# A change to a kernel

A Trainium2 kernel in raw Bass. Each change is traced through the code before it is run; then its result is given, and at the end why.

## The inputs

From the reference program:

~~~python
D_MODEL = 1024
BATCH = 1
SEQ = 512
DEPTH = 2
MEM_LEN = 256
D_FF = 2816
CONV_CH = 256
CONV_W = 31
SC_CH = 256
SC_W = 3
N_HEADS = 8
HEAD_DIM = 64
ATT_W = N_HEADS * HEAD_DIM
IDX_HEADS = 4
IDX_DIM = 64
TOPK_MAX = 256
Q_BLOCK = 128
ROPE_THETA = 10000.0
XA_HEADS = 4
XA_DIM = D_MODEL // XA_HEADS
MIX_W = CONV_CH + SC_CH + ATT_W
SPLIT_SIZES = (CONV_CH, CONV_CH,
               SC_CH, SC_CH, SC_CH,
               ATT_W, ATT_W, ATT_W,
               IDX_HEADS * IDX_DIM, IDX_DIM, IDX_HEADS)
N_IN = sum(SPLIT_SIZES)
SPLIT_POINTS = tuple(int(v) for v in np.cumsum(SPLIT_SIZES)[:-1])
IDX_SCALE = (IDX_HEADS ** -0.5) * (IDX_DIM ** -0.5)
RET_HEADS = 4
RET_QK_DIM = 64
RET_V_DIM = 128
RET_CHUNK = 128
DIFF_HEADS = 4
DIFF_HEAD_DIM = 64
DIFF_V_DIM = 2 * DIFF_HEAD_DIM
FFN_HIDDEN = ((int(math.ceil(8 * D_MODEL / 3)) + 255) // 256) * 256
NORM_EPS = 1e-6
RET_Q_W = RET_HEADS * RET_QK_DIM
RET_V_W = RET_HEADS * RET_V_DIM
DIFF_V_W = DIFF_HEADS * DIFF_V_DIM
def setup_inputs(seed=0):
    out = dict(first_inputs(seed))
    for name, value in second_inputs(seed + 1).items():
        if name != "x":
            out[name + "_2"] = value
    return out
def setup_inputs(seed=0):
    import zlib
    import numpy as np
    out = dict(_drawn_inputs(seed))
    spreads = {}
    factors = {'ffn1_norm': 3.291,
     'conf_ln_g': 4.903,
     'conf_ln_b': 4.841,
     'xa_norm': 8.0,
     'mem_norm': 8.0,
     'ffn2_norm': 5.337,
     'final_norm': 3.314,
     'ret_norm_2': 17.005,
     'diff_norm_2': 12.894,
     'ffn_norm_2': 2.979,
     'final_norm_2': 8.119}
    for name, (base, spread) in spreads.items():
        noise = np.random.default_rng([zlib.crc32(name.encode()), seed]).standard_normal(out[name].shape)
        drawn = base * np.exp(spread * noise) if base else spread * noise
        out[name] = __import__('jax').numpy.asarray(drawn.astype(out[name].dtype))
    for name, factor in factors.items():
        out[name] = (out[name] * factor).astype(out[name].dtype)
    return out
~~~

## The kernel

This version passes the check below. Parts that the changes do not touch are left out, as marked.

~~~python
import math
from contextlib import ExitStack, contextmanager
import numpy as np
import concourse.bass as bass
from concourse import mybir
F32 = mybir.dt.float32
F32R = mybir.dt.float32r
I32 = mybir.dt.int32
ACT = mybir.ActivationFunctionType
ALU = mybir.AluOpType
AX_X = mybir.AxisListType.X
P = 128
S = 512
D = 1024
F = 2816
KT = D // P
NQ = S // P
MEM = 256
RING = 4
CH = KT * P
BIG = 1e30
TAKEN = -3e38
EPS = 1e-6
LN_EPS = 1e-5
TAPS, SC_TAPS = 31, 3
TOPK = 128
ROUNDS = TOPK // 8
PAD, SC_PAD = TAPS - 1, SC_TAPS - 1
MADE, ADDED = 2 * TAPS, 2 * TAPS - 2
LOG_GAMMA = [math.log(1.0 - 2.0 ** (-5 - h)) for h in range(4)]
SLOPE = [2.0 ** (-8.0 * (h + 1) / 4) for h in range(4)]
LAM_INIT = [0.8 - 0.6 * math.exp(-0.3 * m) for m in range(2)]
TWO_PI = (6.28125, 0.0019350051879882812, 2 * math.pi - 6.28125 - 0.0019350051879882812)
ROUND = 1.5 * 2 ** 23
C_ID, C_ONE, C_ROT, C_DIST, C_NEG, C_DEC, C_BIG, C_INV = 0, 128, 256, 384, 896, 1408, 1920, 2048
C_N = C_INV + 1
G_FFN1, G_FINAL, G_MIX, G_XA, G_MEM, G_FFN2, G_ATTN2, G_FINAL2, G_FFNN2 = 0, 16, 24, 40, 56, 72, 88, 104, 112
G_DW, G_DWB = 128, 252
G_JOINT = 280
G_LNG, G_LNB, G_SC, G_RET, G_DIF = 256, 260, 264, 276, 278
G_N = 3 * P
# ... lines 42 to 45 left out
C_AV, C_AG, C_BG, C_CG, C_BH, C_Q, C_K, C_V = 3, 5, 7, 9, 11, 13, 17, 21
IN2 = [12, 16, 20, 21, 13, 17, 22, 23, 14, 18, 0, 2, 15, 19, 4, 5, 1, 3, 6, 7, 8, 9, 10, 11]
D_Q, D_K, D_V = [0, 4, 8, 12], [1, 5, 9, 13], [2, 6]
R_Q, R_K, R_V, R_G = [10, 16], [11, 17], [14, 18], 20
VALUES2 = [c + e for c in D_V + R_V for e in range(2)]
ITEM0 = 4
R_SLOTS = [12, 13, 14, 15, 18, 19, 20, 21]
R_HEADS = {16: (0, 1), 22: (2, 3)}
R_BACK = {20: (0, 1)}
F_GROUPS = [(0, 8), (8, 8), (16, 6)]
F_TILES = F // P
N_FFN = 2 * F_TILES + KT * len(F_GROUPS)
O_MIX = N_FFN
O_OUT = O_MIX + len(IN1)
O_WQ = O_OUT + 8
O_KV = O_WQ + 8
O_WO = O_KV + 16
# ... lines 63 to 68 left out
FREE = -1
L2_AT = [2 * N_L1, 2 * N_L1 + N_L2]
assert all((n + c) % RING < 3 for n in L2_AT for c in D_V + R_V)
LAG = 3
ROPES, SCORES1, TRANS1, PV1, PVMM1 = 11, 32, 48, 12, 8
TAP_STEPS = range(7, 24)
def taps_at(c):
    n = len(TAP_STEPS)
    return range((c - TAP_STEPS[0]) * MADE // n, (c - TAP_STEPS[0] + 1) * MADE // n) if c in TAP_STEPS else range(0)
ROUNDS_AT = [0] * 3 + [2, 2, 1, 3, 3, 4, 3, 3, 3] + [2] * 9 + [2, 1, 1]
LATE_ROUNDS = [0, 1, 1]
assert sum(ROUNDS_AT) + sum(LATE_ROUNDS) == 3 * ROUNDS
def rounds_before(p):
    return sum(ROUNDS_AT[:p])
WTILES = [0, 128, 384, 768]
def constants():
    c = np.zeros((P, C_N), np.float32)
    p = np.arange(P)[:, None]
    m = np.arange(S)[None, :]
    c[:, C_ID:C_ID + P] = np.eye(P)
    for j in range(P):
        c[j + 32 if j % 64 < 32 else j - 32, C_ROT + j] = -1.0 if j % 64 < 32 else 1.0
    dist = 384 + p - m
    c[:, C_DIST:C_DIST + S] = dist
    c[:, C_NEG:C_NEG + S] = np.where(dist >= 0, 0.0, -BIG)
    c[:, C_DEC:C_DEC + S] = np.where(m - p >= 0, m - p, 1e9)
    c[:, C_BIG:C_BIG + P] = np.where(np.arange(P)[None, :] <= p, 0.0, BIG)
    inv = (10000.0 ** (-np.arange(0, 64, 2) / 64)).astype(np.float32)
    c[:, C_INV] = inv[np.arange(P) % 32]
    c[:, C_ONE:C_ONE + P] = 1.0
    return c
class At:
    def __init__(self, base, i=0):
        self.base, self.i = base, i
        self.slot, self.no, self.turn = base % RING, base + 4 * i, base // RING + i
    def plus(self, c):
        return At(self.base + c, self.i)
def swapped(n, c):
    return c if (n - c % 2) % RING < 3 else c ^ 1
class Chain:
    def __init__(self, sem):
        self.sem, self.base, self.k = sem, 0, 0
    def done(self, eng, ins):
        ins.then_inc(self.sem, 1)
        self.k += 1
        eng.wait_ge(self.sem, self.base + self.k)
    @contextmanager
    def loop(self, eng, start, end, per):
        base, k = self.base, self.k
        with eng.Fori(start, end) as i:
            self.base = base + (i - start) * per
            yield i
            assert self.k == k + per, f"per should be {self.k - k}"
        self.base, self.k = base, k + per * (end - start)
def two_blocks(nc, A, out):
    ctx = ExitStack()
    with ctx:
        def sb(name, shape, dt=F32):
            return ctx.enter_context(nc.sbuf_tensor(name, shape, dt))
        def sem(name):
            return ctx.enter_context(nc.semaphore(name))
# ... lines 130 to 138 left out
        with ExitStack() as operands:
            u_hi, u_lo, h_hi, h_lo = (
                operands.enter_context(nc.sbuf_tensor(n, [P, KT * S], F32R)) for n in ("u_hi", "u_lo", "h_hi", "h_lo"))
        spare = sb("spare", [P, 4 * KT * S])
        U_HI, U_LO, H_HI = 0, KT, 2 * KT
        bank = [ctx.enter_context(nc.psum_tensor(f"bank{i}", [P, S], F32)) for i in range(8)]
        def from_slot(n):
            return [bank[(n + i) % RING] for i in range(RING)] + bank[RING:]
        def two_slots(w, p, k):
            slots = slice(p.slot, p.slot + 2) if p.slot < 3 else slice(0, RING, 3)
            return w[:, slots, k * P:(k + 1) * P]
        def block_at(p, t, banks=None):
            o = banks[t // 2] if banks else bank[(p.slot + t // 2) % RING]
            return o[:, t % 2 * 2 * P:t % 2 * 2 * P + 2 * P]
        def view(at, n):
            return mem[:, at:at + n]
        def tile(t, k, n=1):
            if isinstance(k, int):
                return t[:, k * S:(k + n) * S]
            return t[:, bass.ds(k * S, n * S)]
        def col(k):
            return par[:, k:k + 1] if isinstance(k, int) else par[:, bass.ds(k, 1)]
        def f32(ap):
            return ap.bitcast(F32)
# ... lines 163 to 165 left out
        y_buf = [view(13572, S), view(14084, S)]
        square, diag = y_buf
        rope_t = view(14596, S)
        sumsq = rope_t
        conv = [view(15108, S), view(15620, S)]
        gate_t, tanh_t, up_t = view(0, S), view(S, S), view(2 * S, S)
        pair_s = [[tile(spare, U_HI + 2 * b + i) for i in range(2)] for b in range(4)]
        px = [tile(spare, U_HI + 4 + i)[:, 0:MEM] for i in range(4)]
        q_t, k_t, v_t = view(0, 2048), view(2048, 2048), view(4096, 2048)
        work = [view(6144 + WTILES[t], P * (t + 1)) for t in range(NQ)]
        pt = [[view(7424 + 1664 * i, 2048) for i in range(2)],
              [spare[:, U_LO * S + 1664 * i:U_LO * S + 1664 * i + 2048] for i in range(2)]]
        q_idx = [view(7424 + S * h, S) for h in range(2)]
        a_pad = [view(9472 + (PAD + S) * i, PAD + S) for i in range(2)]
        k_idx = view(10556, S)
        tap_t = [tile(spare, H_HI + 6 + i) for i in (0, 1, KT, KT + 1)]
        rot_c, rot_s, rstd_2 = (tile(spare, H_HI + i) for i in (4, 5, KT + 4))
        relu_t = [view(8448 + S * i, S) for i in range(2)]
        c_pad = [view(11520 + (SC_PAD + S) * i, SC_PAD + S) for i in range(2)]
        b_gate = [view(12548 + S * i, S) for i in range(2)]
        yb_t = [view(10752, S), b_gate[0]]
        qx = view(0, 4096)
        km, vm = view(4096, 2048), view(6144, 2048)
        mem_in = view(8192, 2048)
        ptx = [view(10240 + 1024 * i, 1024) for i in range(2)]
        dq_t, dk_t, dv_t = view(0, 1024), view(1024, 1024), view(2048, 2048)
# ... lines 192 to 213 left out
        var, inv = small[:, 24:28], small[:, 28:32]
# ... lines 215 to 224 left out
        D_BANK = ((4, 5), (0, 1))
        V_BANK = (7, 4)
        R_BANK = (6, 5)
        I_BANK = (4, 5, 6, 7)
        S_BANK, T_BANK = (4, 5, 3), (6, 7)
# ... lines 230 to 234 left out
        rounded = sem("rounded")
        split = sem("split")
        tiles = sem("tiles")
        taken = sem("taken")
        u_rounded, u_ready = sem("u_rounded"), sem("u_ready")
        sq_sum = sem("sq_sum")
        stat_mm, stat_var, stat_inv, stat_diag, stat_bc, rstd_set = (
            sem(n) for n in ("stat_mm", "stat_var", "stat_inv", "stat_diag", "stat_bc", "rstd_set"))
        x_set, x_tr = sem("x_set"), sem("x_tr")
        par_tr, par_set, tab_set, pool_set = sem("par_tr"), sem("par_set"), sem("tab_set"), sem("pool_set")
        tab_sin = sem("tab_sin")
        f_tanh, f_prod, f_rounded, f_ready = sem("f_tanh"), sem("f_prod"), sem("f_rounded"), sem("f_ready")
        rot_mm, roped = sem("rot_mm"), sem("roped")
        k_low = sem("k_low")
        wi_tr, wi_set = sem("wi_tr"), sem("wi_set")
        idx_mm, idx_relu, idx_add = sem("idx_mm"), sem("idx_relu"), sem("idx_add")
        pads, a_tanh, a_glu = sem("pads"), sem("a_tanh"), sem("a_glu")
        tap_made, tap_added = sem("tap_made"), sem("tap_added")
        y_made, y_rounded, y_ready = sem("y_made"), sem("y_rounded"), sem("y_ready")
        v_mm, v_set = sem("v_mm"), sem("v_set")
        ln_mean, ln_cent, ln_sq, ln_mm, ln_v, ln_i, ln_d, ln_bc, ln_y, ln_z, ln_t = (
            sem(n) for n in ("ln_mean", "ln_cent", "ln_sq", "ln_mm", "ln_v", "ln_i", "ln_d", "ln_bc", "ln_y", "ln_z", "ln_t"))
        masked = sem("masked")
        s_mm, s_min, p_exp, p_norm, t_mm, t_set, pv_mm = (
            sem(n) for n in ("s_mm", "s_min", "p_exp", "p_norm", "t_mm", "t_set", "pv_mm"))
# ... lines 260 to 269 left out
        W = {n: A[n].rearrange("l (k p) n -> l p k n", p=P) for n in (
# ... lines 271 to 274 left out
        def _(sp_e):
            def load(p, w, l, k0, kn, c, width=P):
                sp_e.wait_ge(split, p.no + 1)
                dst = raw[:, p.slot, 0:kn * P].rearrange("p (k n) -> p k n", n=P)[:, :, 0:width]
                cols = slice(c, c + width) if isinstance(c, int) else bass.ds(c, width)
                sp_e.dma_start(dst, w[l, :, k0:k0 + kn, cols]).then_inc(raw_in[p.slot], 16)
            def load_ffn(n, l, gate, up, down, ahead=0):
                for f0, fn in F_GROUPS:
                    with sp_e.Fori(0 if f0 else ahead, fn // 2) as i:
                        for j in range(4):
                            load(At(n + j, i), W[up if j % 2 else gate], l, 0, KT, (i * 2 + (f0 + j // 2)) * P)
                    n = n + 2 * fn
                    with sp_e.Fori(0, 2) as i:
                        for j in range(4):
                            load(At(n + j, i), W[down], l, f0, fn, (i * 4 + j) * P)
                    n = n + 8
            def load_plain(n, l, name, chunks, first=0, values=False):
                with sp_e.Fori(0, chunks // 4) as i:
                    for j in range(4):
                        load(At(n + j, i), W[name], l, 0, KT, (i * 4 + (first + (swapped(n + j, j) if values else j))) * P)
# ... lines 295 to 319 left out
            for l in range(2):
                n = L1_AT[l]
                load_ffn(n, l, "ffn1_w_gate", "ffn1_w_up", "ffn1_w_down", ahead=1 - l)
                for c in range(N_IN1):
                    first, width = IN1[c if c < C_V else C_V + swapped(n + O_MIX + c, c - C_V)]
                    load(At(n + O_MIX + c), W["w_in"], l, 0, KT, first, width)
                    if c == 9:
                        sp_e.wait_ge(roped, ROPES * l + 1)
                        sp_e.dma_start(k_idx[64:P, :], k_idx[0:64, :]).then_inc(k_low, 16)
                load_plain(n + O_OUT, l, "w_out", 8)
# ... lines 330 to 348 left out
        def _(pe):
            mm = nc.tensor.matmul
            def chunk(p, rhs_hi, rhs_lo, kn=KT, last=None, n=S, ks=None, order=None, to=None, after=None):
                order = order or range(kn)
                ks = ks or order
# ... lines 354 to 371 left out
            def stat(q):
                pe.wait_ge(sq_sum, 8 * q)
                for t in range(NQ):
                    ins = mm(bank[7][:, t:t + 1], sumsq[:, t * P:(t + 1) * P], one, start=True, stop=True)
                if q == 8:
                    for t in range(NQ):
                        ins = mm(bank[7][:, NQ + t:NQ + t + 1], j_sum[:, t * P:(t + 1) * P], one, start=True, stop=True)
                ins.then_inc(stat_mm, 1)
            def spread(q):
                pe.wait_ge(stat_diag, q + 1)
                mm(bank[7][:, :], ones, diag, start=True, stop=True).then_inc(stat_bc, 1)
            def first_two(p, q, j, **kw):
                last = (u_ready, 8 * q + 8)
                if j == 0:
                    pe.wait_ge(u_ready, 8 * q + 6)
                chunk(p, u_hi, u_lo, last=last if j == 0 else None)
                if j == 0 and q and q != 8:
                    stat(q)
                if j == 1 and q and q != 8:
                    spread(q)
            def result_transpose(k):
                pe.wait_ge(z_rounded, k + 1)
                if k >= 2:
                    pe.wait_ge(x_set, 16 + k - 1)
                for t in range(NQ):
                    ins = nc.tensor.transpose(bank[4 + k % 2][:, t * P:(t + 1) * P], z_in[:, k * S + t * P:k * S + (t + 1) * P], ident)
                ins.then_inc(x_tr, 1)
# ... lines 399 to 432 left out
            def plain(at, chunks, hi, lo, n=S, last=None):
                if last is not None:
                    pe.wait_ge(last[0], last[1] - 2)
                    for j in range(4):
                        chunk(At(at + j), hi, lo, n=n, last=last if j == 0 else None)
                with pe.Fori(0 if last is None else 1, chunks // 4) as i:
                    for j in range(4):
                        chunk(At(at + j, i), hi, lo, n=n)
            def rotate(r0, r, n, src, rows=P):
                pe.wait_ge(taken, n + RING + 1)
                if r >= 2:
                    pe.wait_ge(roped, r0 + r - 1)
                mm(bank[R_BANK[r % 2]][0:rows, :], rot[0:rows, 0:rows], src[0:rows, :], start=True, stop=True).then_inc(rot_mm, 1)
            def transposes(e, src, blocks, to, width=P):
                for j in range(blocks):
                    ins = nc.tensor.transpose(bank[to][:, j * P:(j + 1) * P], src[:, j * P:(j + 1) * P], ident)
                ins.then_inc(e, 1)
            def values(p, hi, lo, blocks, outs, last, n=S, after=None):
# ... lines 451 to 456 left out
                for t, o in zip(blocks, outs):
# ... lines 458 to 464 left out
                    elif t == 1:
                        ins.then_inc(v_mm, 1)
            def values_half(n, c, hi, lo, to=None, after=None):
                p, blocks = At(n - c % 2), (2, 3) if c % 2 else (0, 1)
                values(p, hi, lo, blocks, [block_at(p, t, to) for t in blocks], NQ - 1, after=after)
# ... lines 470 to 480 left out
            for l in range(2):
                L = L1_AT[l]
# ... lines 483 to 485 left out
                for c in range(N_IN1):
# ... lines 487 to 489 left out
                        chunk(At(n0 + c), u_hi, u_lo)
                    else:
                        values_half(n0 + c, c - C_V, u_hi, u_lo)
                    p = c - 1
                    if p == 1:
                        rotate(r0, 0, n0, y_buf[0], 64)
                        for t in range(NQ):
                            ins = nc.tensor.transpose(bank[7][:, 4 * t:4 * t + 4], y_buf[0][64:68, t * P:(t + 1) * P],
                                                      const[64:68, C_ID + 64:C_ID + 68])
                        ins.then_inc(wi_tr, 1)
                    if 1 <= p < 3:
                        rotate(r0, p, n0 + p, y_buf[p % 2])
                    if C_Q <= p < C_V:
                        rotate(r0, 3 + p - C_Q, n0 + p, y_buf[p % 2])
                    if p == 3:
                        pe.wait_ge(roped, r0 + 3)
                        pe.wait_ge(k_low, 16 * (l + 1))
                    if 3 <= p < 6:
                        for i in range(4 * p - 12, 4 * p - 8):
                            t, h = 1 + i // 4, i % 4
                            rows = slice(64 * (h % 2), 64 * (h % 2) + 64)
                            if i >= 4:
                                pe.wait_ge(idx_relu, 12 * l + i - 3)
                            mm(bank[I_BANK[i % 4]][:, 0:P * (t + 1)], q_idx[h // 2][rows, t * P:(t + 1) * P],
                               k_idx[rows, 0:P * (t + 1)], start=True, stop=True).then_inc(idx_mm, 1)
                s0, t0 = SCORES1 * l, TRANS1 * l
                pe.wait_ge(roped, r0 + ROPES)
                pe.wait_ge(taken, n0 + N_IN1 + RING)
                pe.wait_ge(v_set, 10 * l + 6)
                def pv_pair(c):
                    pe.wait_ge(t_set, t0 + 8 * c + 8)
                    if c:
                        pe.wait_ge(o_ready, PV1 * l + c)
                    for j in range(NQ):
                        for e in range(2):
                            at = j * S + 64 * (2 * c + e)
                            ins = mm(turned[2][64 * e:64 * e + 64, j * P:S], v_t[:, at:at + 64],
                                     pt[c % 2][e][:, j * S:j * 3 * P + S], start=j == 0, stop=j == NQ - 1)
                    ins.then_inc(pv_mm, 1)
# ... lines 529 to 584 left out
                s0, t0 = SCORES1 * l + 16, TRANS1 * l + 32
                pe.wait_ge(taken, n0 + 8 + RING)
                pe.wait_ge(v_set, 10 * l + 10)
                for i in range(16 + LAG + 2):
# ... lines 589 to 614 left out
            for l in range(2):
                L = L2_AT[l]
# ... lines 617 to 620 left out
                def free_bank(c):
                    if c < 12:
                        return None
                    if c in (R_V[0] + 2, R_V[1] + 2):
                        pe.wait_ge(v_set, v0 + 8 + 3 * R_V.index(c - 2))
                        return FREE
                    return L + (c - 4 if c < 14 else c - 2)
                def blocks_of(c):
                    pe.wait_ge(taken, L + c + RING + 1)
                def d_scores(i):
                    h, t = divmod(i, NQ)
                    if t == 0:
                        blocks_of(D_K[h])
                    if i:
                        pe.wait_ge(s_min, s0 + i)
                    at = h % 2 * S
                    for j in range(2):
                        rows = slice(64 * j, 64 * j + 64)
                        ins = mm(bank[4 + j][:, 0:P * (t + 1)], dq_t[rows, at + t * P:at + (t + 1) * P],
                                 dk_t[rows, at:at + P * (t + 1)], start=True, stop=True)
                    ins.then_inc(s_mm, 1)
                def d_transposes(i):
                    pe.wait_ge(p_norm, s0 + i + 1)
                    if i:
                        pe.wait_ge(t_set, t0 + i)
                    if i == 0:
                        blocks_of(4)
                    if i >= 6 and i % 4 == 2:
                        pe.wait_ge(o_ready, o0 + (i - 6) // 4 + 1)
                    transposes(t_mm, d_s[i % 4][0], i % 4 + 1, 6)
# ... lines 651 to 664 left out
                def d_back(h):
                    pe.wait_ge(d_scaled, 4 * l + h + 1)
                    pe.wait_ge(t_set, t0 + min(4 * h + 6, 16))
                    transposes(d_tr, d_z, NQ, 6)
# ... lines 669 to 681 left out
                def r_values(h):
                    e, x_ = divmod(h, 2)
                    pe.wait_ge(r_dec, 8 * l + 4 * e + 4)
                    blocks_of(R_V[e] + 1)
                    pe.wait_ge(v_set, v0 + 6 + 3 * (e + 1))
                    for t in range(NQ):
                        for j in range(t + 1):
                            ins = mm(r_bank[x_][:, t * P:(t + 1) * P], sd[x_][j][:, (t - j) * P:(t - j + 1) * P],
                                     rv_t[:, j * S + h * P:j * S + (h + 1) * P], start=j == 0, stop=j == t)
                    ins.then_inc(rpv_mm, 1)
                def r_back(h):
                    pe.wait_ge(r_scaled, 4 * l + h + 1)
                    pe.wait_ge(s_min, s0 + 16)
                    if h >= 2:
                        pe.wait_ge(r_out, 4 * l + h - 1)
                    transposes(r_tr, r_z[h % 2], NQ, 4 + h % 2)
# ... lines 698 to 733 left out
                def some(c, ks):
                    chunk(At(n0 + c), h_hi, h_lo, ks=ks, order=order)
# ... lines 736 to 759 left out
        def _(act):
            a = nc.scalar.activation
            chain = Chain(chain_a)
            def round_weights(p, ahead=RING):
                act.wait_ge(raw_in[p.slot], (p.turn + (1 + ahead // 4)) * 16)
                if ahead:
                    act.wait_ge(tiles, p.no + 1)
                a(w_hi[:, p.slot, :], raw[:, p.slot, :], ACT.Copy).then_inc(rounded, 1)
            def finish(q, k, gain):
                a(tile(u_hi, k), tile(x, k), ACT.Copy, scale=col(gain)).then_inc(u_rounded, 1)
            def keep_rstd(q):
                act.wait_ge(stat_bc, q + 1)
                a(rstd[:, :], bank[7][:, :], ACT.Copy).then_inc(rstd_set, 1)
            def step(p, more=True):
                if more:
                    round_weights(p)
            def ffn(n, q, f, gain, more=True, joint=False):
                for g, (f0, fn) in enumerate(F_GROUPS):
                    def pair(p, f_at, h_at):
                        step(p)
                        act.wait_ge(taken, p.no + RING + 1)
                        a(tanh_t, gate_t, ACT.Tanh, scale=0.5).then_inc(f_tanh, 1)
                        step(p.plus(1))
                        act.wait_ge(f_prod, F_TILES * f + f_at + 1)
                        a(tile(h_hi, h_at), gate_t, ACT.Copy).then_inc(f_rounded, 1)
# ... lines 785 to 799 left out
                    def down(p, k, more):
                        step(p, more)
                        if end:
                            act.wait_ge(taken, p.no + RING + 1)
                            finish(q + 1, k, gain + k)
                        if end and joint:
                            a(tile(j_sq, k), tile(x, k), ACT.Square, scale=col(G_FINAL + k)).then_inc(j_squared, 1)
# ... lines 807 to 816 left out
            def plain_finish(n, q, gain):
                with act.Fori(0, 2) as i:
                    for j in range(4):
                        step(At(n + j, i))
                        act.wait_ge(taken, At(n + j, i).no + RING + 1)
                        finish(q, i * 4 + j, i * 4 + (gain + j))
            def values_stored(v0, n, c, dst, scales, to=None, more=True):
                p = At(n - c % 2)
                if c % 2:
                    act.wait_ge(tiles, p.no + 2)
                else:
                    act.wait_ge(v_mm, v0 + c // 2 + 1)
                for t in (2,) if c % 2 else (0, 1):
                    at = t * S + c // 2 * 2 * P
                    a(dst[:, at:at + 2 * P], block_at(p, t, to), ACT.Copy, scale=scales[:, t:t + 1]).then_inc(v_set, 1)
                if c % 2 and more:
                    step(p)
                    step(p.plus(1))
# ... lines 835 to 854 left out
            for l in range(2):
                L = L1_AT[l]
# ... lines 857 to 859 left out
                for c in range(N_IN1):
                    if c < C_V:
                        step(At(n0 + c))
                    if c == 1:
                        keep_rstd(q)
                    p = c - 1
                    if 3 <= p < 6:
                        for i in range(4 * p - 12, 4 * p - 8):
                            act.wait_ge(idx_mm, 12 * l + i + 1)
                            if i >= 2:
                                act.wait_ge(idx_add, 12 * l + i - 1)
                            n = P * (i // 4 + 2)
                            a(relu_t[i % 2][:, 0:n], bank[I_BANK[i % 4]][:, 0:n], ACT.Relu).then_inc(idx_relu, 1)
                    if c in (C_AG, C_AG + 1):
                        act.wait_ge(taken, n0 + c + RING + 1)
                        a(y_buf[c % 2], y_buf[c % 2], ACT.Tanh, scale=0.5).then_inc(a_tanh, 1)
                    for n in taps_at(c):
                        i, j = n % 2, n // 2
                        if n < 2:
                            act.wait_ge(a_glu, 4 * l + i + 1)
                        if n >= 6:
                            act.wait_ge(tap_added, ADDED * l + n - 5)
                        w, src = col(G_DW + 2 * (TAPS * l + j) + i), a_pad[i][:, j:j + S]
                        if j == 0:
                            ins = a(conv[i], src, ACT.Identity, scale=w, bias=col(G_DWB + 2 * l + i))
                        else:
# ... lines 886 to 890 left out
                for i in range(16 + LAG + 3):
# ... lines 892 to 915 left out
                    if i in (10, 11):
# ... lines 917 to 920 left out
                        act.wait_ge(ln_z, 2 * l + c + 1)
                        a(y_buf[c], conv[c], ACT.Tanh, scale=0.5).then_inc(ln_t, 1)
                    if i in (12, 13):
                        c = i - 12
# ... lines 925 to 975 left out
            for l in range(2):
                L = L2_AT[l]
# ... lines 978 to 981 left out
                def decays(e):
                    if e:
                        act.wait_ge(r_dec, 8 * l + 4)
                    for x_ in range(2):
                        a(decay_t[x_], const[:, C_DEC:C_DEC + S], ACT.Exp, scale=LOG_GAMMA[2 * e + x_]).then_inc(dec_set, 1)
                def squares(src, junk, sums, e):
                    for t in range(NQ):
                        ins = a(junk[:, t * P:(t + 1) * P], src[:, t * P:(t + 1) * P], ACT.Square, accum_out=sums[:, t:t + 1])
                    ins.then_inc(e, 1)
                def scale_tokens(dst, src, by, e):
                    for t in range(NQ):
                        ins = a(dst[:, t * P:(t + 1) * P], src[:, t * P:(t + 1) * P], ACT.Copy, scale=by[:, t:t + 1])
                    ins.then_inc(e, 1)
                def d_copy(i):
                    act.wait_ge(t_mm, t0 + i + 1)
                    if i >= 4:
                        act.wait_ge(pv_mm, pv0 + i - 3)
                    a(d_pt[i % 4], bank[6][:, 0:P * (i % 4 + 1)], ACT.Copy).then_inc(t_set, 1)
                def d_exp(i):
                    act.wait_ge(s_min, s0 + i + 1)
                    for j in range(2):
                        p_ = d_s[i % 4][j]
                        ins = a(p_, p_, ACT.Exp, bias=neg_max[2 * (i % 4) + j], scale=-1.0, accum_out=row_sum[2 * (i % 4) + j])
                    ins.then_inc(p_exp, 1)
                def r_scale(h):
                    act.wait_ge(r_inv_set, 2 * l + h // 2 + 1)
                    scale_tokens(r_z[h % 2], turned[2 + h % 2], r_var[:, 4 * h:4 * h + 4], r_scaled)
                def r_copy(h):
                    act.wait_ge(r_tr, 4 * l + h + 1)
                    a(z_t[h], bank[4 + h % 2][:, :], ACT.Copy, scale=col(G_RET + l)).then_inc(r_out, 1)
                def r_round(h):
                    act.wait_ge(r_gated, 4 * l + h + 1)
                    a(tile(h_hi, h), z_t[h], ACT.Copy).then_inc(r_rounded, 1)
# ... lines 1015 to 1073 left out
            for t in range(2):
                yt = y_out[:, t * D:(t + 1) * D]
                a(yt, yt, ACT.Copy, scale=inv[:, t:t + 1]).then_inc(y_scaled[t], 1)
        @block.vector
        def _(v):
            tt, ts, stt = nc.vector.tensor_tensor, nc.vector.tensor_scalar, nc.vector.scalar_tensor_tensor
            chain = Chain(chain_v)
            def rest_of_weights(p, ahead=RING):
                v.wait_ge(rounded, p.no + ahead + 1)
                tt(w_lo[:, p.slot, :], raw[:, p.slot, :], f32(w_hi[:, p.slot, :]), ALU.subtract).then_inc(split, 1)
            def rest(dst_hi, dst_lo, src, scale, e):
                stt(dst_lo, src, scale, f32(dst_hi), ALU.mult, ALU.subtract).then_inc(e, 1)
            def scaled(dst, p, factor=1.0, src=None):
                v.wait_ge(tiles, p.no + 1)
                stt(dst, (src or bank[p.slot])[:, :], factor, rstd[:, :], ALU.mult, ALU.mult).then_inc(taken, 1)
            def values_taken(v0, n, c, dst, scales, to=None, more=True):
                p, at = At(n - 1), 3 * S + c // 2 * 2 * P
                v.wait_ge(tiles, p.no + 2)
                v.wait_ge(v_set, v0 + c // 2 * 3 + 3)
                ts(dst[:, at:at + 2 * P], block_at(p, 3, to), scales[:, 3:4], None, ALU.mult).then_inc(taken, 2)
                if more:
                    rest_of_weights(p)
                    rest_of_weights(p.plus(1))
            def make_diag(values, to, e):
                for t in range(NQ):
                    ins = ts(to[:, t * P:(t + 1) * P], ident, values[:, t:t + 1], None, ALU.mult)
                ins.then_inc(e, 1)
# ... lines 1101 to 1115 left out
            def finish(q, k, gain):
                v.wait_ge(u_rounded, k + 8 * q + 1)
                rest(tile(u_hi, k), tile(u_lo, k), tile(x, k), col(gain), u_ready)
            def residual(p, k, factor):
                v.wait_ge(tiles, p.no + 1)
                stt(tile(x, k), bank[p.slot][:, :], factor, tile(x, k), ALU.mult, ALU.add).then_inc(taken, 1)
            def result(k):
                v.wait_ge(x_tr, 8 + k + 1)
                nc.vector.tensor_copy(y_out.rearrange("p (t d) -> p t d", t=NQ)[:, :, k * P:(k + 1) * P],
                                      bank[4 + k % 2][:, :].rearrange("p (t n) -> p t n", n=P)).then_inc(x_set, 1)
            def ffn(n, q, f, gain, factor, more=True):
                for g, (f0, fn) in enumerate(F_GROUPS):
                    def gate(p, f_at):
                        if f_at is not None:
                            v.wait_ge(f_ready, F_TILES * f + (f_at - 1) + 1)
                        v.wait_ge(tiles, p.no + 1)
                        tt(gate_t, bank[p.slot][:, :], rstd[:, :], ALU.mult).then_inc(taken, 1)
                    def up(p, f_at, h_at):
                        v.wait_ge(tiles, p.no + 1)
                        tt(up_t, bank[p.slot][:, :], rstd[:, :], ALU.mult).then_inc(taken, 1)
                        v.wait_ge(f_tanh, F_TILES * f + f_at + 1)
                        chain.done(v, stt(gate_t, tanh_t, 1.0, gate_t, ALU.add, ALU.mult))
                        tt(gate_t, gate_t, up_t, ALU.mult).then_inc(f_prod, 1)
                        rest_of_weights(p)
                        v.wait_ge(f_rounded, F_TILES * f + f_at + 1)
                        rest(tile(h_hi, h_at), tile(h_lo, h_at), gate_t, 1.0, f_ready)
# ... lines 1142 to 1175 left out
            def plain_finish(n, q, gain):
                with v.Fori(0, 2) as i:
                    for j in range(4):
                        residual(At(n + j, i), i * 4 + j, 1.0)
                        rest_of_weights(At(n + j, i))
                        finish(q, i * 4 + j, i * 4 + (gain + j))
            def normalise(i, p, s_at):
                v.wait_ge(p_exp, s_at + 1)
                chain.done(v, nc.vector.reciprocal(row_inv[i % 4], row_sum[i % 4]))
                ts(p, p, row_inv[i % 4], None, ALU.mult).then_inc(p_norm, 1)
# ... lines 1186 to 1194 left out
            v.wait_ge(x_squared, NQ)
            ts(var, var, 1.0 / D, EPS, ALU.mult, ALU.add).then_inc(stat_var, 1)
            v.wait_ge(stat_inv, 1)
            make_diag(inv, diag, stat_diag)
# ... lines 1199 to 1204 left out
            chain.done(v, stt(ang, turns, -TWO_PI[1], ang, ALU.mult, ALU.add))
            stt(cos_t[:, :], turns, -TWO_PI[2], ang, ALU.mult, ALU.add).then_inc(tab_set, 1)
            v.wait_ge(tab_sin, 1)
            chain.done(v, stt(cos_t[:, :], sin_t[:, :], -2.0, sin_t[:, :], ALU.mult, ALU.mult))
            chain.done(v, ts(cos_t[:, :], cos_t[:, :], 1.0, None, ALU.add))
            stt(sin_t[:, :], sin_t[:, :], 2.0, cos_half, ALU.mult, ALU.mult).then_inc(tab_set, 1)
            for i in range(2):
                pr = lam_in[:, 2 * i * P:(2 * i + 1) * P]
# ... lines 1213 to 1229 left out
            for l in range(2):
                L = L1_AT[l]
                turned = from_slot(L + O_OUT)
                ffn(L, 4 * l, 2 * l, G_MIX + 8 * l, 0.25)
                n0, q, r0 = L + O_MIX, 4 * l + 1, ROPES * l
                def rotary(p, dst, factor=1.0, rows=P):
                    at = At(n0 + p)
                    v.wait_ge(tiles, at.no + 1)
                    tt(y_buf[p % 2][0:rows, :], bank[at.slot][0:rows, :], rot_s[0:rows, :], ALU.mult)
                    if rows < P:
                        tt(y_buf[0][64:68, :], bank[at.slot][64:68, :], rstd[64:68, :], ALU.mult)
                    stt(dst[0:rows, :], bank[at.slot][0:rows, :], factor, rot_c[0:rows, :], ALU.mult, ALU.mult).then_inc(taken, 1)
                def combine(r, p, dst, factor=1.0, rows=P):
                    v.wait_ge(rot_mm, r0 + r + 1)
                    v.wait_ge(taken, n0 + p + RING + 1)
                    stt(dst[0:rows, :], bank[R_BANK[r % 2]][0:rows, :], factor, dst[0:rows, :], ALU.mult, ALU.add).then_inc(roped, 1)
                def top_rounds(first, last):
                    for n in range(first, min(last, 3 * ROUNDS)):
                        w = work[1 + n // ROUNDS]
                        chain.done(v, nc.vector.max(max8, w))
                        chain.done(v, nc.vector.match_replace(w, max8, w, TAKEN))
                def take(c):
                    at = At(n0 + c)
                    if c == 0:
                        rotary(0, k_idx, rows=64)
                    elif c < C_AV:
                        rotary(c, q_idx[c - 1])
                    elif c < C_AG:
                        if c == C_AV:
                            v.wait_ge(pads, l + 1)
                        scaled(a_pad[c - C_AV][:, PAD:], at)
                    elif c < C_BG:
                        scaled(y_buf[c % 2], at)
                    elif c < C_CG:
                        scaled(b_gate[c - C_BG], at)
                    elif c < C_BH:
                        if c == C_CG:
                            for i in range(2):
                                chain.done(v, nc.vector.memset(c_pad[i][:, 0:SC_PAD], 0.0))
                        v.wait_ge(tiles, at.no + 1)
                        tt(c_pad[c - C_CG][:, SC_PAD:], bank[at.slot][:, :], rstd_2, ALU.mult).then_inc(taken, 1)
                    elif c < C_Q:
                        v.wait_ge(tiles, at.no + 1)
                        v.wait_ge(taken, n0 + C_CG + c - C_BH + RING + 1)
                        cp = c_pad[c - C_BH][:, SC_PAD:]
                        tt(cp, bank[at.slot][:, :], cp, ALU.mult).then_inc(taken, 1)
                    elif c < C_K:
                        rotary(c, tile(q_t, c - C_Q), -0.125)
                    elif c < C_V:
                        rotary(c, tile(k_t, c - C_K))
                def rounds():
                    top_rounds(rounds_before(p), rounds_before(p + 1))
                for c in range(N_IN1):
                    if c == 0:
                        rest_of_weights(At(n0))
                        norm_scale(q)
                        continue
                    if c == 1:
                        v.wait_ge(rstd_set, q + 1)
                        tt(rot_s, rstd[:, :], sin_t[:, :], ALU.mult)
                        tt(rstd_2, rstd[:, :], rstd[:, :], ALU.mult)
                        chain.done(v, tt(rot_c, rstd[:, :], cos_t[:, :], ALU.mult))
                        take(0)
                    if c == 2:
                        combine(0, 0, k_idx, rows=64)
                        v.wait_ge(wi_tr, l + 1)
                        ts(w_idx, bank[7][:, 0:16], 1.0 / 16, None, ALU.mult).then_inc(wi_set, 1)
                    if c < C_V:
                        take(c)
                        rest_of_weights(At(n0 + c))
                    elif (c - C_V) % 2:
                        values_taken(10 * l, n0 + c, c - C_V, v_t, inv)
                    p = c - 1
                    if 1 <= p < 3:
                        combine(p, p, q_idx[p - 1])
                    if p == 3:
                        v.wait_ge(wi_set, l + 1)
                    if 3 <= p < 6:
                        for i in range(4 * p - 12, 4 * p - 8):
                            t, h = 1 + i // 4, i % 4
                            v.wait_ge(idx_relu, 12 * l + i + 1)
                            if h:
                                v.wait_ge(idx_add, 12 * l + i)
                            n = P * (t + 1)
                            base = work[t] if h else const[:, C_NEG + S - n:C_NEG + S]
                            stt(work[t], relu_t[i % 2][:, 0:n], w_idx[:, 4 * t + h:4 * t + h + 1], base, ALU.mult, ALU.add)\
                                .then_inc(idx_add, 1)
                        v.wait_ge(idx_add, 12 * l + 4 * p - 8)
                    if p in (C_AG, C_AG + 1):
                        i = p - C_AG
                        v.wait_ge(a_tanh, 2 * l + i + 1)
                        ap = a_pad[i][:, PAD:]
                        stt(ap, y_buf[p % 2], 1.0, ap, ALU.add, ALU.mult).then_inc(a_glu, 1)
                        v.wait_ge(a_glu, 4 * l + i + 1)
                    if C_Q <= p < C_K:
                        combine(3 + p - C_Q, p, tile(q_t, p - C_Q), -0.125)
                    if C_K <= p < C_V:
                        combine(3 + p - C_Q, p, tile(k_t, p - C_K))
                    if p >= 3:
                        rounds()
                def mask_of(t):
                    ts(work[t], work[t], TAKEN / 2, BIG, ALU.is_gt, ALU.mult).then_inc(masked, 1)
                mask_of(1)
                mask_of(2)
                s0, t0 = SCORES1 * l, TRANS1 * l
                for i in range(16 + LAG + 4):
                    if i < 16:
                        t, b = i % 4, i % 4
                        n = P * (t + 1)
                        v.wait_ge(s_mm, s0 + i + 1)
# ... lines 1340 to 1366 left out
                    if i in (1, 2):
                        c = i - 1
                        if c == 0:
                            v.wait_ge(taken, n0 + C_Q + RING)
                        g = G_SC + 2 * SC_TAPS * l + c
                        chain.done(v, ts(yb_t[c], c_pad[c][:, 0:S], col(g), None, ALU.mult))
# ... lines 1373 to 1381 left out
                    if i == 5:
                        v.wait_ge(ln_mean, l + 1)
                        for c in range(2):
                            stt(conv[c], turned[3][:, :], -1.0 / 256, conv[c], ALU.mult, ALU.add).then_inc(ln_cent, 1)
                    if i == 7:
                        v.wait_ge(ln_mm, l + 1)
                        ts(ln_var, turned[3][:, 0:NQ], 1.0 / 256, LN_EPS, ALU.mult, ALU.add).then_inc(ln_v, 1)
                    if i == 8:
                        v.wait_ge(ln_i, l + 1)
# ... lines 1391 to 1395 left out
                    if i in (12, 13):
                        c = i - 12
                        v.wait_ge(ln_t, 2 * l + c + 1)
                        stt(conv[c], y_buf[c], 1.0, conv[c], ALU.add, ALU.mult).then_inc(a_glu, 1)
                    if i in (14, 15):
                        c = i - 14
# ... lines 1402 to 1456 left out
            for l in range(2):
                L = L2_AT[l]
# ... lines 1459 to 1463 left out
                def take2(c):
                    at, src = At(L + c), bank[6] if c == 4 else turned[c % 4] if c < 12 else x_bank[c % 2]
                    if c in D_Q:
                        scaled(tile(dq_t, D_Q.index(c) % 2), at, -0.125, src)
                    elif c in D_K:
                        scaled(tile(dk_t, D_K.index(c) % 2), at, 1.0, src)
                    elif c in R_Q:
                        scaled(tile(rq_t, R_Q.index(c)), at, 1.0, src)
                    elif c in R_K:
                        scaled(tile(rk_t, R_K.index(c)), at, 0.125, src)
                    else:
                        scaled(gate_s[c - R_G], at, 1.0, src)
# ... lines 1476 to 1488 left out
                def d_normalise(i):
                    b = i % 4
                    p0, p1 = d_s[b]
                    r0_, r1_ = row_inv[2 * b], row_inv[2 * b + 1]
                    v.wait_ge(p_exp, s0 + i + 1)
                    chain.done(v, nc.vector.reciprocal(small[:, 16 + 2 * b:18 + 2 * b], small[:, 8 + 2 * b:10 + 2 * b]))
                    chain.done(v, ts(r1_, r1_, neg_lam[:, l:l + 1], None, ALU.mult))
                    chain.done(v, ts(p1, p1, r1_, None, ALU.mult))
                    stt(p0, p0, r0_, p1, ALU.mult, ALU.add).then_inc(p_norm, 1)
                def r_decay(r):
                    e, j = divmod(r, NQ)
                    if j == 0:
                        v.wait_ge(dec_set, 4 * l + 2 * e + 2)
                        if e:
                            v.wait_ge(rpv_mm, 4 * l + 2)
                    v.wait_ge(r_mm, 8 * l + r + 1)
                    for x_ in range(2):
                        ins = tt(sd[x_][j], r_bank[x_][:, 0:S - j * P], decay_t[x_][:, 0:S - j * P], ALU.mult)
                    ins.then_inc(r_dec, 1)
                def variance(sums, e):
                    ts(sums, sums, 1.0 / P, EPS, ALU.mult, ALU.add).then_inc(e, 1)
                def gate(h):
                    v.wait_ge(g_tanh, 4 * l + h + 1)
                    chain.done(v, stt(gate_s[h], tanh_g[h % 2], 1.0, gate_s[h], ALU.add, ALU.mult))
                def gated(h):
                    v.wait_ge(r_out, 4 * l + h + 1)
                    stt(z_t[h], z_t[h], 0.5, gate_s[h], ALU.mult, ALU.mult).then_inc(r_gated, 1)
                def r_rest(h):
                    v.wait_ge(r_rounded, 4 * l + h + 1)
                    rest(tile(h_hi, h), tile(h_lo, h), z_t[h], 1.0, r_ready)
                for c in range(24):
# ... lines 1520 to 1543 left out
                    if l == 0 and 4 <= c < 12:
                        k = c - 4
                        if k == 0:
                            v.wait_ge(j_set, 1)
                        stt(tile(x, k), tile(x, k), col(G_FINAL + k), j_scale, ALU.mult, ALU.mult).then_inc(x_set, 1)
                    if c - 1 >= R_G:
                        gate(c - 1 - R_G)
# ... lines 1551 to 1576 left out
            v.wait_ge(stat_mm, 12)
            ts(var, bank[7][:, 0:NQ], 1.0 / D, EPS, ALU.mult, ALU.add).then_inc(stat_var, 1)
            v.wait_ge(stat_inv, 13)
            v.wait_ge(x_set, 24)
            for t in range(2, NQ):
                yt = y_out[:, t * D:(t + 1) * D]
                ts(yt, yt, inv[:, t:t + 1], None, ALU.mult).then_inc(y_scaled[t], 1)
        @block.gpsimd
        def _(pool):
            tt, ts = nc.gpsimd.tensor_tensor, nc.gpsimd.tensor_scalar
            chain = Chain(chain_p)
            def add_square(k):
                chain.done(pool, tt(square, tile(x, k), tile(x, k), ALU.mult))
                tt(sumsq, sumsq, square, ALU.add).then_inc(sq_sum, 1)
            def clear_sum():
                chain.done(pool, nc.gpsimd.memset(sumsq, 0.0))
# ... lines 1593 to 1607 left out
            def norm_inv(q):
                pool.wait_ge(stat_var, q + 1)
                if q == 8:
                    chain.done(pool, tt(j_inv, j_var, minus_half[:, 0:NQ], ALU.pow))
                tt(inv, var, minus_half[:, 0:NQ], ALU.pow).then_inc(stat_inv, 1)
            nc.gpsimd.memset(par_in[:, 2 * P:3 * P], 0.0).then_inc(pool_set, 1)
            nc.gpsimd.memset(minus_half, -0.5).then_inc(pool_set, 1)
# ... lines 1615 to 1617 left out
            for l in range(2):
                L = L1_AT[l]
# ... lines 1620 to 1648 left out
            for l in range(2):
                L = L2_AT[l]
# ... lines 1651 to 1653 left out
                def power(var_, c, ready, count, e):
                    pool.wait_ge(ready, count)
                    tt(var_[:, c], var_[:, c], minus_half[:, c], ALU.pow).then_inc(e, 1)
# ... lines 1657 to 1666 left out
INPUTS = [
# ... lines 1668 to 1673 left out
def kernel(**inputs):
    import concourse.bacc as bacc
    from concourse.bass_utils import run_bass_kernel_spmd as run
    nc = bacc.Bacc("TRN2", target_bir_lowering=False, num_devices=1)
    arrays = {f"in_{name}": np.ascontiguousarray(inputs[name]) for name in INPUTS}
    arrays["in_consts"] = constants()
    aps = {name[3:]: nc.dram_tensor(name, a.shape, mybir.dt.from_np(a.dtype), kind="ExternalInput").ap()
           for name, a in arrays.items()}
    out = nc.dram_tensor("out", (1, S, D), F32, kind="ExternalOutput").ap()
    two_blocks(nc, aps, out)
    r = run(nc, [arrays], core_ids=[0])
    return r.results[0]["out"]
~~~

## The check

Each version is built for the chip and then run in the instruction-level simulator with its race detector on. The run must end, and the outputs must be finite and agree with the reference within bounds. A version can fail by a data race, a semaphore race, a deadlock, NaN or inf, wrong values, a read of memory that it has not written, or a refusal by the build. The simulator fills memory that was never written with NaN and refuses most reads of bytes that still belong to an earlier tile. The race detector takes semaphore waits and drains, with what follows from them, as order. Queue order serves between TensorE's matmuls and transposes, except in the row-tile case below; on another engine it does not order a compute instruction's write after an earlier compute instruction's read, whatever the distance. It also counts as data races, when nothing orders them, two engines on one PSUM bank and 32-partition quadrant, reads included; two matmuls from different row tiles of one tiling mode into one bank and quadrant; and two Pool instructions in which different Q7 cores both read or both write the same 16 partitions, the cores being counted from each operand's start partition. A wait on an engine's compute instruction covers its earlier compute instructions. Most reads of SBUF or PSUM bytes last written under another tensor's name are refused, padding included.

## Change 1, to the kernel above

~~~diff
--- before.py
+++ after.py
@@ -87,14 +87,14 @@
     m = np.arange(S)[None, :]
     c[:, C_ID:C_ID + P] = np.eye(P)
     for j in range(P):
-        c[j + 32 if j % 64 < 32 else j - 32, C_ROT + j] = -1.0 if j % 64 < 32 else 1.0
+        c[j + 32 if j % 64 < 32 else j - 32, C_ROT + j] = 1.0
     dist = 384 + p - m
     c[:, C_DIST:C_DIST + S] = dist
     c[:, C_NEG:C_NEG + S] = np.where(dist >= 0, 0.0, -BIG)
     c[:, C_DEC:C_DEC + S] = np.where(m - p >= 0, m - p, 1e9)
     c[:, C_BIG:C_BIG + P] = np.where(np.arange(P)[None, :] <= p, 0.0, BIG)
     inv = (10000.0 ** (-np.arange(0, 64, 2) / 64)).astype(np.float32)
-    c[:, C_INV] = inv[np.arange(P) % 32]
+    c[:, C_INV] = inv[np.arange(P) % 32] * np.where(np.arange(P) % 64 < 32, 1.0, -1.0)
     c[:, C_ONE:C_ONE + P] = 1.0
     return c
 class At:
@@ -176,6 +176,7 @@
         pt = [[view(7424 + 1664 * i, 2048) for i in range(2)],
               [spare[:, U_LO * S + 1664 * i:U_LO * S + 1664 * i + 2048] for i in range(2)]]
         q_idx = [view(7424 + S * h, S) for h in range(2)]
+        halves = q_idx
         a_pad = [view(9472 + (PAD + S) * i, PAD + S) for i in range(2)]
         k_idx = view(10556, S)
         tap_t = [tile(spare, H_HI + 6 + i) for i in (0, 1, KT, KT + 1)]
@@ -244,7 +245,7 @@
         par_tr, par_set, tab_set, pool_set = sem("par_tr"), sem("par_set"), sem("tab_set"), sem("pool_set")
         tab_sin = sem("tab_sin")
         f_tanh, f_prod, f_rounded, f_ready = sem("f_tanh"), sem("f_prod"), sem("f_rounded"), sem("f_ready")
-        rot_mm, roped = sem("rot_mm"), sem("roped")
+        rot_mm, roped, changed = sem("rot_mm"), sem("roped"), sem("changed")
         k_low = sem("k_low")
         wi_tr, wi_set = sem("wi_tr"), sem("wi_set")
         idx_mm, idx_relu, idx_add = sem("idx_mm"), sem("idx_relu"), sem("idx_add")
@@ -499,8 +500,6 @@
                         ins.then_inc(wi_tr, 1)
                     if 1 <= p < 3:
                         rotate(r0, p, n0 + p, y_buf[p % 2])
-                    if C_Q <= p < C_V:
-                        rotate(r0, 3 + p - C_Q, n0 + p, y_buf[p % 2])
                     if p == 3:
                         pe.wait_ge(roped, r0 + 3)
                         pe.wait_ge(k_low, 16 * (l + 1))
@@ -870,6 +869,15 @@
                                 act.wait_ge(idx_add, 12 * l + i - 1)
                             n = P * (i // 4 + 2)
                             a(relu_t[i % 2][:, 0:n], bank[I_BANK[i % 4]][:, 0:n], ACT.Relu).then_inc(idx_relu, 1)
+                    if C_Q <= p < C_V:
+                        act.wait_ge(taken, n0 + p + RING + 1)
+                        if p == C_Q:
+                            act.wait_ge(idx_relu, 12 * (l + 1))
+                        if p >= C_Q + 2:
+                            act.wait_ge(roped, r0 + 3 + p - C_Q - 1)
+                        for h in range(4):
+                            at, to = 32 * h, 32 * (h ^ 1)
+                            act.dma_start(halves[p % 2][to:to + 32, :], y_buf[p % 2][at:at + 32, :]).then_inc(changed, 16)
                     if c in (C_AG, C_AG + 1):
                         act.wait_ge(taken, n0 + c + RING + 1)
                         a(y_buf[c % 2], y_buf[c % 2], ACT.Tanh, scale=0.5).then_inc(a_tanh, 1)
@@ -1243,6 +1251,9 @@
                     v.wait_ge(rot_mm, r0 + r + 1)
                     v.wait_ge(taken, n0 + p + RING + 1)
                     stt(dst[0:rows, :], bank[R_BANK[r % 2]][0:rows, :], factor, dst[0:rows, :], ALU.mult, ALU.add).then_inc(roped, 1)
+                def combine_halves(p, dst, factor):
+                    v.wait_ge(changed, 64 * (8 * l + p - C_Q + 1))
+                    stt(dst, halves[p % 2], factor, dst, ALU.mult, ALU.add).then_inc(roped, 1)
                 def top_rounds(first, last):
                     for n in range(first, min(last, 3 * ROUNDS)):
                         w = work[1 + n // ROUNDS]
@@ -1294,6 +1305,10 @@
                         combine(0, 0, k_idx, rows=64)
                         v.wait_ge(wi_tr, l + 1)
                         ts(w_idx, bank[7][:, 0:16], 1.0 / 16, None, ALU.mult).then_inc(wi_set, 1)
+                    if C_Q <= c - 2 < C_K:
+                        combine_halves(c - 2, tile(q_t, c - 2 - C_Q), -0.125)
+                    if C_K <= c - 2 < C_V:
+                        combine_halves(c - 2, tile(k_t, c - 2 - C_K), 1.0)
                     if c < C_V:
                         take(c)
                         rest_of_weights(At(n0 + c))
@@ -1321,10 +1336,6 @@
                         ap = a_pad[i][:, PAD:]
                         stt(ap, y_buf[p % 2], 1.0, ap, ALU.add, ALU.mult).then_inc(a_glu, 1)
                         v.wait_ge(a_glu, 4 * l + i + 1)
-                    if C_Q <= p < C_K:
-                        combine(3 + p - C_Q, p, tile(q_t, p - C_Q), -0.125)
-                    if C_K <= p < C_V:
-                        combine(3 + p - C_Q, p, tile(k_t, p - C_K))
                     if p >= 3:
                         rounds()
                 def mask_of(t):
~~~

### Trace

1. The diff in order.
 - `constants()`: the rot matrix becomes a plain swap (+1 everywhere). The sign moves into column `C_INV`: positive where p % 64 < 32, negative otherwise.
 - `halves = q_idx`: two [P, 512] views of `mem` at 7424 and 7936, now a second use of those bytes.
 - New semaphore `changed`.
 - PE: `rotate` is removed for C_Q <= p < C_V, that is p = 13..20. This drops 8 matmuls per layer, their `rot_mm` increments and their use of banks 6 and 5.
 - Activation queue: at iteration c = p+1, four DMAs of 32 partitions each go from `y_buf[p % 2]` to `halves[p % 2]`, each adding 16 to `changed`.
 - Vector: `combine_halves` waits on `changed`, adds `halves` into q_t or k_t and increments `roped`. It runs at iteration c = p+2, before `take(c)`.
 - Vector: the old `combine` calls for q and k are removed.

2. Signs. Does the swap give the same rotation? The old matmul gives out[j] = -src[j+32] for j % 64 < 32 and out[j] = +src[j-32] otherwise, with src = projection * rstd * sin. Now sin is odd in the angle, so rows with p % 64 >= 32 carry -sin. Then out[j] = src[j+32] is the negative product, and out[j] = src[j-32] stays positive. Both match. `cos_t` comes from 1 - 2 sin², which is even. The half-angle lines, `cos_half` among them, are partly left out. The printed subtraction of turns is linear in the angle, and `ROUND` = 1.5 * 2^23 serves either sign. The three rotations that stay on PE use the same matrix and the same `rot_s`, with rows 0:64 for k_idx. The DMA blocks have at = 32h and to = 32(h^1): 0 to 32, 32 to 0, 64 to 96, 96 to 64. That is the same swap. The values agree as far as the printed lines show.

3. Operands. A DMA from the Activation queue between SBUF views of one dtype is legal: no cast and no PSUM. `stt(dst, halves, factor, dst)` has both inputs starting at partition 0, so the quadrants are equal. `halves[p%2]` is fully written by its four blocks under the name `mem` before the read.

4. Reuse of q_idx. The last index matmuls are issued at p = 5. At p = 13 the Activation queue waits `idx_relu` >= 12(l+1). Each relu follows its `idx_mm`, so all reads of q_idx are over. The first halves write is closed by `act.wait_ge(idx_relu, 12 * (l + 1))`. The same bytes become `pt[0]` later. PE's scores wait `roped` >= r0 + 11, and 3 + 8 = 11 increments come per layer, so that count holds.

5. Buffer turns. DMA p writes `halves[p % 2]`, read by combine p-2. For p = 15 the wait is `roped` >= r0+4, which is the combine of 13; for p = 20 it is r0+9, the combine of 18. Right. `y_buf[p % 2]` is rewritten by `rotary(p+2)` inside `take(p+2)`, after `combine_halves(p)`, whose wait on `changed` is meant to cover the DMA's read. dst was written by `rotary(p)` on Vector; the Activation queue waited for its `taken` before the DMA, so a sound `changed` wait carries that order too. Everything rests on this wait.

6. Is the `changed` wait sound? Layer 0:
 - Vector c = 13: take(13), `taken` increments.
 - Activation c = 14, p = 13: waits that `taken`, issues 4 DMAs (64 in all).
 - Vector c = 14: take(14), `taken` increments. `combine_halves` has not run yet, since c - 2 = 12.
 - Activation c = 15, p = 14: waits `taken` for 14 and issues 4 more DMAs. The `roped` wait applies only from p = 15, and nothing waits for the first four.
 - Vector c = 15: `v.wait_ge(changed, 64)`.

 The eight DMAs can be in flight together, with up to 128 of increments outstanding. The wait for 64 can be met by a part of the first four plus a part of the second four.

7. Does another order rescue it? The second four wait for take(14), which precedes the wait for 64 in Vector's program. There is no edge from that wait to their issue. The Trainium skill (DMA: Bandwidth & Descriptors) says that completion is not FIFO per issuing engine, that data on different SDMA engines is unordered, and that two DMAs in flight sharing a semaphore can let a wait pass before the earlier one lands. Being on one queue does not help.

8. A middle trip. p = 16 waits `roped` r0+6, the combine of 14, and `taken` of 16. The set of 15 and the set of 16 are both open while Vector waits 64 * 3 = 192. The same holds at p = 17..20. Only the final wait, 64 * 8 = 512, has no later set in its layer. The fault is structural: it does not need an unusual timing for the waits to be ambiguous. Its consequence is that `halves` may be read, and `y_buf` rewritten, before the DMA is done.

9. Removed increments. Who else counts `rot_mm`? The surviving `combine` has `v.wait_ge(rot_mm, r0 + r + 1)` with r0 = ROPES * l = 11l. Before the change, PE gave 11 per layer. Now it gives 3: r = 0, 1, 2. Layer 0 waits 1, 2, 3, all met. Layer 1 waits 12 at r = 0, while PE has given 3 and then 4, and cannot exceed 6. Vector stands at `combine(0, 0, k_idx, rows=64)` in layer 1. PE then needs `roped` r0+1 before r = 2, so nothing advances. That is a certain hang, if reached.

10. Other cycles in layer 0. Vector c = 15 waits for Activation c = 14, which needs tiles and `taken` of 13, both earlier. Activation p = 15 needs combine 13, done at Vector c = 15 before take(15). The last, p = 20, is combined at c = 22, within N_IN1 = 25 (C_V = 21 plus 4 value chunks). No cycle here.

11. Weighing. Two faults stand: the `changed` count, shared by two sets of DMAs in flight, first met in layer 0 at the wait for 64; and the `rot_mm` hang in layer 1. Both follow from the printed waits on every schedule, since the missing order does not depend on timing. The simulated run meets the first a whole layer earlier, and a detector that takes only waits and drains as order should report it there. If it were silent on the semaphore, the hang would follow. Forecast: a semaphore race, with deadlock as the alternative.

Verdict before the run: it fails with a semaphore race (chance of passing: 2 in 100).

### Result

The version failed with a semaphore race.

~~~text
SemaphoreRace: DVE (I-21000) waits for semaphore $149 changed >= 64, which can be met by Activation (I-15628) (incremented it to 16), Activation (I-15629) (incremented it to 32), Activation (I-15630) (incremented it to 48), Activation (I-15631) (incremented it to 64) and also by Activation (I-15629) (incremented it to 32), Activation (I-15630) (incremented it to 48), Activation (I-15631) (incremented it to 64), Activation (I-15644) (incremented it to 80): on hardware the wait may pass after either.
~~~

## Trying a fix

Step 6 found this fault: Vector's `changed` >= 64 is meant for Activation's I-15628 to I-15631, yet I-15644, from the next set, can replace I-15628. A repair needs one semaphore per half. Step 9's `rot_mm` count, three per layer now, must be mended too.

~~~diff
--- before.py
+++ after.py
@@ -246,5 +246,6 @@
         tab_sin = sem("tab_sin")
         f_tanh, f_prod, f_rounded, f_ready = sem("f_tanh"), sem("f_prod"), sem("f_rounded"), sem("f_ready")
-        rot_mm, roped, changed = sem("rot_mm"), sem("roped"), sem("changed")
+        rot_mm, roped = sem("rot_mm"), sem("roped")
+        changed = [sem("changed0"), sem("changed1")]
         k_low = sem("k_low")
         wi_tr, wi_set = sem("wi_tr"), sem("wi_set")
@@ -878,5 +879,5 @@
                         for h in range(4):
                             at, to = 32 * h, 32 * (h ^ 1)
-                            act.dma_start(halves[p % 2][to:to + 32, :], y_buf[p % 2][at:at + 32, :]).then_inc(changed, 16)
+                            act.dma_start(halves[p % 2][to:to + 32, :], y_buf[p % 2][at:at + 32, :]).then_inc(changed[p % 2], 16)
                     if c in (C_AG, C_AG + 1):
                         act.wait_ge(taken, n0 + c + RING + 1)
@@ -1249,9 +1250,9 @@
                     stt(dst[0:rows, :], bank[at.slot][0:rows, :], factor, rot_c[0:rows, :], ALU.mult, ALU.mult).then_inc(taken, 1)
                 def combine(r, p, dst, factor=1.0, rows=P):
-                    v.wait_ge(rot_mm, r0 + r + 1)
+                    v.wait_ge(rot_mm, 3 * l + r + 1)
                     v.wait_ge(taken, n0 + p + RING + 1)
                     stt(dst[0:rows, :], bank[R_BANK[r % 2]][0:rows, :], factor, dst[0:rows, :], ALU.mult, ALU.add).then_inc(roped, 1)
                 def combine_halves(p, dst, factor):
-                    v.wait_ge(changed, 64 * (8 * l + p - C_Q + 1))
+                    v.wait_ge(changed[p % 2], 64 * (4 * l + (p - C_Q) // 2 + 1))
                     stt(dst, halves[p % 2], factor, dst, ALU.mult, ALU.add).then_inc(roped, 1)
                 def top_rounds(first, last):
~~~

Each half has four sets per layer, so its waits run 64 to 256, then 320 to 512. Set p + 2 is issued only after `roped` shows that `combine_halves` of p ran, so its increments follow the earlier wait. In layer 1 the `taken` waits give that order. `rot_mm` now asks 1 to 3, then 4 to 6, as PE supplies. The risk left is one more semaphore and the unprinted angle lines under the flipped sign. Chance of passing: 85 in 100.

The patched version passed the check.

The simulated run passes; the patched version was not run on a chip. The patch cures the fault and keeps the two halves, so two sets may still overlap. The try says "A repair needs one semaphore per half", but that is one cure: with one semaphore, a `roped` wait for the combine of p - 1 would also do, giving up the overlap. The `rot_mm` hunk was not tested alone; the printed counts support it.

## Why change 1 failed

The rule behind the message is that an increment which a wait does not count, but which can replace one that it counts, must be ordered after the wait, or after the increments that the wait counts; I-15644 was ordered after neither. The Trainium skill (DMA: Bandwidth & Descriptors) supports it: completion is not FIFO per issuing engine, and two DMAs in flight on one semaphore can let a wait pass on stale data. Before the change, `rot_mm` counted TensorE matmuls, which complete in program order. With the DMAs a chip could read stale `halves`; the change was not run there.

The trace in hindsight. The forecast of a semaphore race was right. Step 6 decided it, and step 7 rightly refused to count on the queue.

Step 8 is false in one number: "p = 16 waits `roped` r0+6, the combine of 14". The code gives r0 + 3 + 16 - 13 - 1 = r0+5, and the combine of 14 is indeed the fifth increment. Its conclusion stands.

Step 9's second fault was never met in a run, since the race ended the first one.

Step 2 rested partly on left-out sine lines; the passing run, which keeps the sign change, settles that doubt in the simulator.

To carry over. When several sets of DMAs count on one semaphore, check that the next set's increments are ordered after the wait on the previous set, or after the increments that this wait counts. When increments are removed, recount every surviving wait on their semaphore.
